# Reordered start-up transposes and a redistributed final RMS norm (scatter order, square scratch, split mean, output order)

A Trainium2 kernel in raw Bass, reviewed for correctness before it was run.

## The reference

~~~python
import jax, jax.numpy as jnp
from jax import lax
import numpy as np
D_MODEL = 1024
BATCH = 1
SEQ = 512
DEPTH = 1
HEAD_DIM = 64
A_Q_HEADS = 8
A_KV_HEADS = 2
A_GROUP = A_Q_HEADS // A_KV_HEADS
B_GROUPS = ((128, 1), (512, 4), (2048, 16))
B_HEADS_PER_GROUP = 4
B_HEADS = B_HEADS_PER_GROUP * len(B_GROUPS)
GRID_W = 64
ROPE_THETA = 10000.0
Q_BLOCK = 128
N_EXPERTS = 16
EXPERT_FF = 1024
EC_CAPACITY_FACTOR = 2
NORM_EPS = 1e-6
NEG_INF = -1e30
A_Q_W = A_Q_HEADS * HEAD_DIM
A_KV_W = A_KV_HEADS * HEAD_DIM
B_W = B_HEADS * HEAD_DIM
B_OUT_W = B_HEADS_PER_GROUP * HEAD_DIM
N_IN = A_Q_W + 2 * A_KV_W + 3 * B_W + 2 * D_MODEL
kernel_name = "hybrid_gqa2drope_dilated_alibi_ecmoe"
def rms_norm(x, g):
    xf = x.astype(jnp.float32)
    y = xf * lax.rsqrt(jnp.mean(xf * xf, axis=-1, keepdims=True) + NORM_EPS)
    return (y * g.astype(jnp.float32)).astype(x.dtype)
def axial_rope_tables(seq):
    rows = seq // GRID_W
    row_id = jnp.repeat(jnp.arange(rows, dtype=jnp.float32), GRID_W)
    col_id = jnp.tile(jnp.arange(GRID_W, dtype=jnp.float32), rows)
    half = HEAD_DIM // 2
    inv_freq = 1.0 / (ROPE_THETA ** (jnp.arange(0, half, 2, dtype=jnp.float32) / half))
    ang_r = row_id[:, None] * inv_freq[None, :]
    ang_c = col_id[:, None] * inv_freq[None, :]
    return (jnp.cos(ang_r)[:, None, :], jnp.sin(ang_r)[:, None, :],
            jnp.cos(ang_c)[:, None, :], jnp.sin(ang_c)[:, None, :])
def _rotate(x, cos, sin):
    n = x.shape[-1] // 2
    x1, x2 = x[..., :n], x[..., n:]
    return jnp.concatenate([x1 * cos - x2 * sin, x2 * cos + x1 * sin], axis=-1)
def apply_axial_rope(x, tables):
    cos_r, sin_r, cos_c, sin_c = tables
    xf = x.astype(jnp.float32)
    half = HEAD_DIM // 2
    out = jnp.concatenate([_rotate(xf[..., :half], cos_r, sin_r),
                           _rotate(xf[..., half:], cos_c, sin_c)], axis=-1)
    return out.astype(x.dtype)
def axial_gqa_attention(q, k, v, q_g, k_g):
    bsz, seq, _ = q.shape
    q = rms_norm(q.reshape(bsz, seq, A_Q_HEADS, HEAD_DIM), q_g)
    k = rms_norm(k.reshape(bsz, seq, A_KV_HEADS, HEAD_DIM), k_g)
    v = v.reshape(bsz, seq, A_KV_HEADS, HEAD_DIM)
    tables = axial_rope_tables(seq)
    q = apply_axial_rope(q, tables) * (HEAD_DIM ** -0.5)
    k = apply_axial_rope(k, tables)
    q = q.reshape(bsz, seq, A_KV_HEADS, A_GROUP, HEAD_DIM)
    def block(s0):
        qb = lax.dynamic_slice_in_dim(q, s0, Q_BLOCK, axis=1)
        s = jnp.einsum('bqkgd,bskd->bkgqs', qb, k).astype(jnp.float32)
        p = jax.nn.softmax(s, axis=-1).astype(v.dtype)
        return jnp.einsum('bkgqs,bskd->bqkgd', p, v)
    starts = jnp.arange(seq // Q_BLOCK, dtype=jnp.int32) * Q_BLOCK
    o = lax.map(block, starts)
    return jnp.moveaxis(o, 0, 1).reshape(bsz, seq, A_Q_W)
def dilated_window_attention(q, k, v):
    bsz, seq, _ = q.shape
    n_g = len(B_GROUPS)
    q = q.reshape(bsz, seq, n_g, B_HEADS_PER_GROUP, HEAD_DIM) * (HEAD_DIM ** -0.5)
    k = k.reshape(bsz, seq, n_g, B_HEADS_PER_GROUP, HEAD_DIM)
    v = v.reshape(bsz, seq, n_g, B_HEADS_PER_GROUP, HEAD_DIM)
    qs = [q[:, :, gi] for gi in range(n_g)]
    ks = [k[:, :, gi] for gi in range(n_g)]
    vs = [v[:, :, gi] for gi in range(n_g)]
    slopes = jnp.exp2(-8.0 * jnp.arange(1, B_HEADS + 1, dtype=jnp.float32) / B_HEADS)
    slopes = slopes.reshape(n_g, B_HEADS_PER_GROUP)
    def block(s0):
        t = s0 + jnp.arange(Q_BLOCK, dtype=jnp.int32)
        outs, lses = [], []
        for gi, (window, dil) in enumerate(B_GROUPS):
            n_side = window // (2 * dil)
            off = np.arange(-n_side, n_side + 1, dtype=np.int32) * dil
            idx = t[:, None] + jnp.asarray(off)[None, :]
            valid = (idx >= 0) & (idx < seq)
            idxc = jnp.clip(idx, 0, seq - 1)
            qb = lax.dynamic_slice_in_dim(qs[gi], s0, Q_BLOCK, axis=1)
            kg = ks[gi][:, idxc]
            vg = vs[gi][:, idxc]
            s = jnp.einsum('bqhd,bqkhd->bhqk', qb, kg).astype(jnp.float32)
            s = s - slopes[gi][:, None, None] * jnp.abs(jnp.asarray(off, jnp.float32))[None, None, :]
            s = jnp.where(valid[None, None], s, NEG_INF)
            lse = jax.nn.logsumexp(s, axis=-1)
            p = jnp.exp(s - lse[..., None]).astype(vg.dtype)
            outs.append(jnp.einsum('bhqk,bqkhd->bqhd', p, vg))
            lses.append(lse)
        w = jax.nn.softmax(jnp.stack(lses, axis=0), axis=0)
        w = jnp.swapaxes(w, 2, 3)[..., None]
        o = jnp.sum(jnp.stack(outs, axis=0).astype(jnp.float32) * w, axis=0)
        return o.astype(v.dtype)
    starts = jnp.arange(seq // Q_BLOCK, dtype=jnp.int32) * Q_BLOCK
    o = lax.map(block, starts)
    return jnp.moveaxis(o, 0, 1).reshape(bsz, seq, B_OUT_W)
def expert_choice_swiglu(h, w_router, w_gate, w_up, w_down):
    bsz, seq, dm = h.shape
    cap = EC_CAPACITY_FACTOR * seq // N_EXPERTS
    aff = jax.nn.softmax(jnp.einsum('bsd,de->bse', h, w_router).astype(jnp.float32), axis=-1)
    g, idx = lax.top_k(jnp.swapaxes(aff, 1, 2), cap)
    xin = jax.vmap(lambda hb, ib: hb[ib])(h, idx)
    a = jnp.einsum('becd,edf->becf', xin, w_gate)
    u = jnp.einsum('becd,edf->becf', xin, w_up)
    y = jnp.einsum('becf,efd->becd', jax.nn.silu(a) * u, w_down) * g[..., None].astype(h.dtype)
    return jax.vmap(lambda ib, yb: jnp.zeros((seq, dm), yb.dtype).at[ib.reshape(-1)].add(yb.reshape(-1, dm)))(idx, y)
def setup_inputs(seed: int = 0) -> dict:
    key = jax.random.key(seed)
    ks = jax.random.split(key, 16)
    f32 = jnp.float32
    nrm = lambda k, shape, fan_in: jax.random.normal(k, shape, f32) * (fan_in ** -0.5)
    gain = lambda k, shape: 1.0 + 0.02 * jax.random.normal(k, shape, f32)
    return {
        "x": jax.random.normal(ks[0], (BATCH, SEQ, D_MODEL), f32),
        "norm1_g": gain(ks[1], (DEPTH, D_MODEL)),
        "w_in": nrm(ks[2], (DEPTH, D_MODEL, N_IN), D_MODEL),
        "b_gates": 0.1 * jax.random.normal(ks[3], (DEPTH, 2 * D_MODEL), f32),
        "q_norm_g": gain(ks[4], (DEPTH, HEAD_DIM)),
        "k_norm_g": gain(ks[5], (DEPTH, HEAD_DIM)),
        "w_o_a": nrm(ks[6], (DEPTH, A_Q_W, D_MODEL), A_Q_W),
        "w_o_b": nrm(ks[7], (DEPTH, B_OUT_W, D_MODEL), B_OUT_W),
        "w_out": nrm(ks[8], (DEPTH, D_MODEL, D_MODEL), D_MODEL),
        "norm2_g": gain(ks[9], (DEPTH, D_MODEL)),
        "w_router": nrm(ks[10], (DEPTH, D_MODEL, N_EXPERTS), D_MODEL),
        "w_gate": nrm(ks[11], (DEPTH, N_EXPERTS, D_MODEL, EXPERT_FF), D_MODEL),
        "w_up": nrm(ks[12], (DEPTH, N_EXPERTS, D_MODEL, EXPERT_FF), D_MODEL),
        "w_down": nrm(ks[13], (DEPTH, N_EXPERTS, EXPERT_FF, D_MODEL), EXPERT_FF),
        "normf_g": gain(ks[14], (D_MODEL,)),
    }
def reference(x, norm1_g, w_in, b_gates, q_norm_g, k_norm_g, w_o_a, w_o_b, w_out,
              norm2_g, w_router, w_gate, w_up, w_down, normf_g):
    splits = np.cumsum([A_Q_W, A_KV_W, A_KV_W, B_W, B_W, B_W, D_MODEL])
    for l in range(DEPTH):
        h = rms_norm(x, norm1_g[l])
        z = jnp.einsum('bsd,dn->bsn', h, w_in[l])
        qa, ka, va, qb, kb, vb, ga, gb = jnp.split(z, splits, axis=-1)
        gate_a = jax.nn.sigmoid(ga + b_gates[l, :D_MODEL])
        gate_b = jax.nn.sigmoid(gb + b_gates[l, D_MODEL:])
        ya = jnp.einsum('bsc,cd->bsd', axial_gqa_attention(qa, ka, va, q_norm_g[l], k_norm_g[l]), w_o_a[l])
        yb = jnp.einsum('bsc,cd->bsd', dilated_window_attention(qb, kb, vb), w_o_b[l])
        x = x + jnp.einsum('bsc,cd->bsd', gate_a * ya + gate_b * yb, w_out[l])
        x = x + expert_choice_swiglu(rms_norm(x, norm2_g[l]), w_router[l], w_gate[l], w_up[l], w_down[l])
    return rms_norm(x, normf_g)
_drawn_inputs = setup_inputs
def setup_inputs(seed=0):
    import zlib
    import numpy as np
    out = dict(_drawn_inputs(seed))
    spreads = {}
    factors = {'norm1_g': 7.175,
     'b_gates': 7.675,
     'q_norm_g': 8.0,
     'k_norm_g': 8.0,
     'norm2_g': 3.278,
     'normf_g': 2.876}
    for name, (base, spread) in spreads.items():
        noise = np.random.default_rng([zlib.crc32(name.encode()), seed]).standard_normal(out[name].shape)
        drawn = base * np.exp(spread * noise) if base else spread * noise
        out[name] = __import__('jax').numpy.asarray(drawn.astype(out[name].dtype))
    for name, factor in factors.items():
        out[name] = (out[name] * factor).astype(out[name].dtype)
    return out
~~~

## The kernel before

This version passed the check below.

Parts that the change does not touch are left out, as marked.

~~~python
import math
from contextlib import ExitStack
import numpy as np
import concourse.bass as bass
from concourse import mybir
ALU = mybir.AluOpType
ACT = mybir.ActivationFunctionType
F32 = mybir.dt.float32
F32R = mybir.dt.float32r
AX = mybir.AxisListType.X
P = 128
SEQ = 512
D = 1024
NT = SEQ // P
KC = D // P
HD = 64
A_HEADS, A_KV = 8, 2
B_GROUPS = ((128, 1), (512, 4), (2048, 16))
NG = len(B_GROUPS)
B_HPG = 4
B_HEADS = NG * B_HPG
A_Q_W, A_KV_W, B_W = A_HEADS * HD, A_KV * HD, B_HEADS * HD
NE = 16
FF = 1024
CAP = 2 * SEQ // NE
EPS = 1e-6
GRID_W = 64
ROPE_THETA = 10000.0
FAR = 1e32
HUGE = 3e38
KIB = 1024
COL_A = 0
COL_BQ = A_Q_W + 2 * A_KV_W
COL_BK = COL_BQ + B_W
COL_BV = COL_BK + B_W
COL_GA = COL_BV + B_W
COL_GB = COL_GA + D
RING = 4
SLOTS = 16
FIRST_PARTED, LAST_PARTED = range(8, 14), range(92, 96)
SCALE = HD ** -0.5
SLOPES = [2.0 ** (-8.0 * (i + 1) / B_HEADS) for i in range(B_HEADS)]
# ... lines 43 to 50 left out
def encoder_block(nc, x, norm1_g, w_in, b_gates, q_norm_g, k_norm_g, w_o_a, w_o_b, w_out, norm2_g,
# ... lines 52 to 60 left out
    OA, OB = A_Q_W // P, B_HPG * HD // P
# ... lines 62 to 105 left out
    LANES = 32 + NE
# ... lines 107 to 124 left out
    HALF = KC // 2
    PART = HALF // 2
    wide_slot = [sb(f"wslot{i}", [HALF * D], kib) for i, kib in
                 enumerate((W0 + 32, 0, 16, W0 + 48, 32, 64, W0 + 64, W0 + 80))]
    wslot = [wide[:, PART * D * i:PART * D * (i + 1)].rearrange("p (k n) -> p k n", n=D)
             for wide in wide_slot for i in range(2)]
# ... lines 131 to 133 left out
    xn_raw = sb("xn_raw", [3, SEQ], 56)
    y_hi = sb("y_hi", [D], 48, F32R)
    y_lo = sb("y_lo", [D], 52, F32R)
    give = sb("give", [2, SEQ], 56, F32R)
    actT = sb("actT", [2, NT, P], 60)
    xinT = sb("xinT", [KC, 2 * CAP], 96)
    pick = sb("pick", [NT, 2, CAP], 100, F32R)
    act = sb("act", [2, SEQ], 105.5)
    xin_next = sb("xin_next", [SEQ], 102)
    slot_aff = sb("slot_aff", [2, 2], 109.5)
    sum_hi = sb("sum_hi", [3, D], W0, F32R)
    sum_lo = sb("sum_lo", [3, D], W0 + 16, F32R)
    ident_r = sb("ident_r", [P], W0 + 12, F32R)
    gf = sb("gf", [D], 100)
    fin = sb("fin", [NT, D], W0)
    g2 = small[:, 8:16]
    g2_rows = small[:, 192:200]
    bg = small[:, 16:32]
    ssq, rstd = small[:, 32:36], small[:, 36:40]
    neg_half = small[:, 40:80]
    ssqA, rstdA = small[:, 80:120], small[:, 120:160]
    nmax, rsum, rinv = small[:, 160:164], small[:, 164:168], small[:, 168:172]
    smax, ssum, sinv = small[:, 172:176], small[:, 176:180], small[:, 180:184]
    ssq_half = small[:, 184:192]
    gq, gk = sb("gq", [HD], W0 + 70), sb("gk", [HD], W0 + 70.25)
    with ExitStack() as ctx:
        def sem(name):
            return ctx.enter_context(nc.semaphore(name))
        psum = ctx.enter_context(nc.psum_tensor("psum", [P, 8, 512], F32))
        bank = [psum[:, i, :] for i in range(8)]
        scores_two = [psum[:, 2 * i:2 * i + 2, :].rearrange("p b n -> p (b n)")[:, 0:SEQ + 2 * P]
# ... lines 165 to 183 left out
        sumsq_done = sem("sumsq_done")
        ms_done = sem("ms_done")
        rstd_done = sem("rstd_done")
        x_normed = sem("x_normed")
# ... lines 188 to 253 left out
        act_done = sem("act_done")
        act_turned = sem("act_turned")
        actT_done = sem("actT_done")
        slots_gathered = sem("slots_gathered")
        slot_aff_done = sem("slot_aff_done")
        ident_r_done = sem("ident_r_done")
        sum_hi_done = sem("sum_hi_done")
        sum_lo_done = sem("sum_lo_done")
        y_hi_done = sem("y_hi_done")
        y_lo_done = sem("y_lo_done")
        scattered = sem("scattered")
        added = sem("added")
        ssq3 = sem("ssq3")
        ssq3_summed = sem("ssq3_summed")
        rstd3 = sem("rstd3")
        fin_done = sem("fin_done")
        out_written = sem("out_written")
        groups = [("tok", kind, p, c) for kind in "av" for p in range(3) for c in range(NT)]
        groups += [("col",) + s for s in strips if s[0] in "qk"]
        groups += [("gate", j, b) for j in range(KC) for b in range(2)]
        groups += [("res", p, c) for p in (0, 1) for c in range(NT)]
        groups += [("res", p, c) for p, c in ((2, 0), (2, 1), (3, 0), (3, 1), (2, 2), (3, 2), (2, 3), (3, 3))]
        g_at = {g: n for n, g in enumerate(groups)}
        bank_of = [n % 4 for n, g in enumerate(groups) if g[0] == "tok"]
        bank_of += [3, 5, 3, 5, 3, 5, 3] + [6, 0, 1, 2, 3] + [6, 6] + [i % 4 for i in range(2 * KC - 2)]
        bank_of += [i % 4 for i in range(2 * NT)] + [i % 2 for i in range(2 * NT)]
        logit_bank = (2, 3, 2, 3)
        by_act = [g[0] in ("tok", "gate") for g in groups]
        NA = A_HEADS * NT
        N_RES = D // P // 2 * NT
        RES0 = g_at[("res", 0, 0)]
        N_COL = 2 * NG * 2
        N_TOK = 6 * NT
# ... lines 287 to 296 left out
        HALVES = [(w, h, e) for e in range(2) for h in range(2) for w in (w_gate, w_up)]
        HALVES += [(w_down, h, e) for e in range(2) for h in range(2)]
        PAIRS = NE // 2
# ... lines 300 to 307 left out
        N_PARTS = 2 * len(HALVES) * PAIRS
# ... lines 309 to 319 left out
            own = [n for n in tenants[place_of(m)] if n <= m and (n % 2 == 0 or parted(n // 2))]
            eng.wait_ge(w_slot_in[place_of(m)], 16 * len(own))
        col_groups = [g for g in groups if g[0] == "col"]
        N_COL_A = 2 * NG + 1
        A_LEAD = 3
        A_FILL = [min(N_COL_A * KC, A_LEAD + 2 + (i + 1) * (N_COL_A * KC - A_LEAD - 2) // (NA - 2)) for i in range(NA)]
        B_FILL = ([2, 3, 4, 5, 6, 8, 8, 8], [3, 6, 8, 8, 11, 14, 16, 16])
        def filled_at(plan, g):
            return next(i for i, steps in enumerate(plan) if steps >= KC * (g + 1))
        def q_of(hp, hh, g):
            if hp and g == 0:
                return qB_next[:, hh, :]
            if hp and g == 1:
                return (oT_hi, oT_lo)[hh][:, OA + 1, :]
            return qB[:, g, hh, :]
        LAST_PIECES = [(0, 0), (2, 0), (0, 1), (2, 1), (1, 0), (3, 0), (1, 1), (3, 1)]
        LAST_TILES = [0, 2, 1, 3]
        SUM_BANKS = {0: 0, 1: 2, 3: 6}
        SUM_TILES = list(SUM_BANKS)
        def sum_of(c, f):
            return bank[SUM_BANKS[c] + f] if c in SUM_BANKS else x2[:, c, SEQ * f:SEQ * f + SEQ]
        def wait_sum(eng, c, f):
            if c in SUM_BANKS:
                eng.wait_ge(scattered, 8 * (PAIRS - 1) + LAST_PIECES.index((c, f)) + 1)
            else:
                eng.wait_ge(added, 8 * (PAIRS - 1) + f + 1)
        LOW_BY_POOL = [(3, 0), (2, 1), (3, 1)]
        def xin_count(p, f):
            return 2 * p + f + 2
        def wait_split(eng, n):
            eng.wait_ge(w_split, n + 1)
        def parts_of(n):
# ... lines 352 to 367 left out
        def _(sp):
            def load_x(c):
                sp.dma_start(x_in[:, c, :], x_t[:, c, :]).then_inc(x_tile_in[c], 16)
            def load_strip(n):
                s = strips[n]
                if n >= RING:
                    wait_split(sp, n - RING)
                raw = w_raw[:, n % RING]
                done = w_raw_in[n % RING]
                if s[0] == "wo":
                    cols = slice(P * s[1], P * (s[1] + 1))
                    sp.dma_start(raw[:, 0:OA, :], w_oa_k[:, :, cols]).then_inc(done, 16)
                    sp.dma_start(raw[:, OA:OA + OB, :], w_ob_k[:, :, cols]).then_inc(done, 16)
                    return
                if s[0] == "out":
                    sp.dma_start(raw, w_out_k[:, :, P * s[1]:P * (s[1] + 1)]).then_inc(done, 16)
                    return
                if s[0] == "q":
# ... lines 386 to 388 left out
                else:
                    col = {"a": COL_A, "v": COL_BV, "ga": COL_GA, "gb": COL_GB}[s[0]] + P * s[1]
                sp.dma_start(raw, w_in_k[:, :, col:col + P]).then_inc(done, 16)
            def rows_of(half):
                p, entry = divmod(half, len(HALVES))
                matrix, h, e = HALVES[entry]
                return matrix[0, 2 * p + e].rearrange("(h p k) n -> h p (k n)", h=2, p=P)[h]
            def load_part(m):
                n = PART * D
                place = place_of(m)
                wait_place_free(sp, m)
                sp.dma_start(wslot[place][:, :, :].rearrange("p k n -> p (k n)"),
                             rows_of(m // 2)[:, n * (m % 2):n * (m % 2) + n]).then_inc(w_slot_in[place], 16)
            def load_half(half):
                if parted(half):
                    load_part(2 * half)
                    load_part(2 * half + 1)
                    return
                wait_place_free(sp, 2 * half)
                wait_place_free(sp, 2 * half + 1)
                place = place_of(2 * half)
                sp.dma_start(wide_slot[place // 2][:, :], rows_of(half)).then_inc(w_slot_in[place], 16)
            load_x(0)
            for n in range(len(strips)):
# ... lines 413 to 416 left out
                if strips[n] == ("wo", 2):
                    sp.wait_ge(pv_done, OA + OB)
                    load_half(0)
                if strips[n] == ("out", 5):
                    sp.wait_ge(branch_done, 2 * KC)
                    for c in range(NT):
                        sp.dma_start(x2[:, c, :], x_t[:, c, :]).then_inc(x_again_in[c], 16)
                    sp.wait_ge(proj_done, g_at[("gate", KC - 1, 1)] + 1)
                    load_half(1)
            load_half(2)
            sp.wait_ge(m_lo_done, KC)
            load_half(3)
            wait_split(sp, len(strips) - 1)
            load_half(4)
            sp.wait_ge(proj_done, len(groups))
            for half in range(5, len(HALVES) * PAIRS):
                load_half(half)
            for n in range(2 * NT):
                c, f = LAST_TILES[n // 2], n % 2
                cols = slice(SEQ * f, SEQ * f + SEQ)
                sp.wait_ge(fin_done, n + 1)
                sp.dma_start(out_t[:, c, cols], fin[:, c, cols]).then_inc(out_written, 16)
            sp.wait_ge(out_written, 16 * 2 * NT)
        @block.gpsimd
        def _(pool):
            pool.memset(neg_half, -0.5).then_inc(neg_half_set, 1)
            pool.memset(aff_wide[:, :, NE:2 * NE], 0.0).then_inc(masks_set, 1)
            pool.wait_ge(neg_half_set, 1)
            def power(sums, into, n, width, counted, done, first):
                pool.tensor_scalar(into, sums, 1.0 / width, EPS, ALU.mult, ALU.add).then_inc(counted, 1)
                pool.wait_ge(counted, first + 1)
                pool.tensor_tensor(into, into, neg_half[:, 0:n], ALU.pow).then_inc(done, 1)
            def rstd_of_x(c):
                pool.wait_ge(sumsq_done, c + 1)
                power(ssq[:, c:c + 1], rstd[:, c:c + 1], 1, D, ms_done, rstd_done, c)
            for c in range(NT):
                rstd_of_x(c)
            w = A_HEADS + A_KV
            for c in range(NT):
                pool.wait_ge(a_sumsq, c + 1)
                power(ssqA[:, w * c:w * c + w], rstdA[:, w * c:w * c + w], w, HD, a_ms, a_rstd, c)
            for c in range(NT):
                pool.wait_ge(sumsq2, c + 1)
                if c == NT - 1:
                    pool.wait_ge(sumsq2, NT + 1)
                    pool.tensor_tensor(ssq[:, c:c + 1], ssq[:, c:c + 1], ssq_half[:, 0:1], ALU.add)\
                        .then_inc(ssq2_summed, 1)
                    pool.wait_ge(ssq2_summed, 1)
                power(ssq[:, c:c + 1], rstd[:, c:c + 1], 1, D, ms_done, rstd2, NT + c)
            pool.wait_ge(logits_done, NT)
            pool.memset(all_rows[:, :].bitcast(F32), 1.0).then_inc(masks_set, 1)
            pool.memset(later[:, 0:1].bitcast(F32), 0.0).then_inc(masks_set, 1)
            pool.memset(same_row[:, :, :, 0], 0.0).then_inc(masks_set, 1)
            pool.memset(same_row[:, :, :, 1:NT], 1.0).then_inc(masks_set, 1)
            for n, (c, h) in enumerate(LOW_BY_POOL):
                pool.wait_ge(xn_copied, n + 1)
                cols = slice(SEQ * h, SEQ * h + SEQ)
                pool.tensor_tensor(xn_lo[:, c, cols], xn_raw[:, n, :], xn_hi[:, c, cols].bitcast(F32),
                                   ALU.subtract).then_inc(xn_lo_pool, 1)
            for i, c in enumerate(LAST_TILES):
                pool.wait_ge(ssq3, 2 * i + 2)
                pool.tensor_tensor(ssq[:, c:c + 1], ssq_half[:, 2 * c:2 * c + 1], ssq_half[:, 2 * c + 1:2 * c + 2],
                                   ALU.add).then_inc(ssq3_summed, 1)
                pool.wait_ge(ssq3_summed, i + 1)
                power(ssq[:, c:c + 1], rstd[:, c:c + 1], 1, D, ms_done, rstd3, 2 * NT + i)
        @block.scalar
        def _(act_):
            act_.dma_start(ident[:, :], identity).then_inc(ident_in, 16)
            act_.dma_start(g1_row[0:1, :], norm1_g).then_inc(g1_in, 16)
            def square_x(c):
                act_.wait_ge(x_tile_in[c], 16)
                if c:
                    act_.wait_ge(sumsq_done, c)
                act_.activation(squares[:, :], x_in[:, c, :], ACT.Square,
                                accum_out=ssq[:, c:c + 1]).then_inc(sumsq_done, 1)
            def high_hT(c):
                act_.wait_ge(x_turned, c + 1)
                act_.activation(hT_hi[:, :, P * c:P * c + P], turned_two[c % 2], ACT.Copy).then_inc(hT_hi_done, 1)
            def split_hi(n):
                arrived = sum(2 if t[0] == "wo" else 1 for t in strips[n % RING:n + 1:RING])
                act_.wait_ge(w_raw_in[n % RING], 16 * arrived)
                if n >= RING:
                    wait_used(act_, n - RING)
                raw, hi, _ = parts_of(n)
                act_.activation(hi, raw, ACT.Copy).then_inc(w_hi_done, 1)
            square_x(0)
            split_hi(0)
# ... lines 504 to 523 left out
            def read_tok(kind, p, c):
# ... lines 525 to 530 left out
                elif p < 2:
                    act_.activation(zA[:, c, 4 * p:4 * p + 4, :], src.rearrange("p (h d) -> p h d", d=HD),
                                    ACT.Copy).then_inc(proj_read_act, 1)
                else:
                    act_.activation(zA[:, c, 8:10, :], src[:, 0:P].rearrange("p (h d) -> p h d", d=HD), ACT.Copy)
                    act_.activation(vA[:, c, :], src[:, P:2 * P], ACT.Copy).then_inc(proj_read_act, 1)
            def read_turned(c):
                for b in range(3):
# ... lines 539 to 545 left out
                    else:
                        dst = kA[:, :, :, cols].rearrange("p k v i -> p (k v) i")
                        act_.activation(dst, src, ACT.Copy).then_inc(a_turned_read, 1)
            for kind, p in (("a", 0), ("a", 1), ("a", 2), ("v", 0), ("v", 1)):
                for c in range(NT):
# ... lines 551 to 579 left out
            def read_o(i):
                act_.wait_ge(pv_done, i + 1)
                act_.activation(oT_hi[:, i, :], tp[2][:, :], ACT.Copy).then_inc(o_hi_done, 1)
            def high_col(g, hh):
                _, kind, grp, hp = col_groups[g]
# ... lines 585 to 651 left out
            for j in range(KC):
# ... lines 653 to 663 left out
                act_.wait_ge(merged, j + 1)
                act_.activation(mT_hi[:, j, :], m_a[:, :], ACT.Copy).then_inc(m_hi_done, 1)
            split_hi(at[("wo", KC - 1)] + RING)
            for n in range(len(strips) - RING, len(strips)):
                split_hi(n)
            def square_x2(n, c, p, cols, into):
                tile_summed(act_, c, p)
                if n:
                    act_.wait_ge(sumsq2, n)
                act_.activation(squares2[:, cols], x2[:, c, cols], ACT.Square, accum_out=into).then_inc(sumsq2, 1)
            def square_tile(c):
                square_x2(c, c, 3, slice(0, D), ssq[:, c:c + 1])
# ... lines 676 to 690 left out
            def high_xn(c):
                act_.wait_ge(rstd2, c + 1)
                act_.activation(xn_hi[:, c, :].rearrange("p (h k i) -> p h k i", h=2, k=HALF),
                                x2[:, c, :].rearrange("p (h i k) -> p h k i", h=2, k=HALF), ACT.Copy,
                                scale=rstd[:, c:c + 1]).then_inc(xn_hi_done, 1)
            for step, c in ((square_tile, 0), (square_tile, 1), (read_h2, 0), (read_h2, 1), (high_xn, 0),
                            (high_xn, 1), (square_tile, 2), (route_exp, 0), (read_h2, 2), (route_exp, 1),
# ... lines 698 to 701 left out
            for n, (c, h) in enumerate(LOW_BY_POOL):
                cols = slice(SEQ * h, SEQ * h + SEQ)
                act_.activation(xn_raw[:, n, :].rearrange("p (k i) -> p k i", k=HALF),
                                x2[:, c, cols].rearrange("p (i k) -> p k i", k=HALF), ACT.Copy,
                                scale=rstd[:, c:c + 1]).then_inc(xn_copied, 1)
            act_.wait_ge(aff_done, NT)
            act_.activation(aff_parts[:, :, :, 0], aff[:, :, :], ACT.Copy).then_inc(aff_hi_done, 1)
            def high_sum(c):
                act_.wait_ge(added, 8 * (PAIRS - 2) + 2 * c + 2)
                act_.activation(sum_hi[:, SUM_TILES.index(c), :], x2[:, c, :], ACT.Copy).then_inc(sum_hi_done, 1)
            def read_first_xin(n):
                act_.wait_ge(gathered, n + 1)
                act_.activation(xin_next[:, 2 * P * n:2 * P * n + 2 * P], bank[6 + n][:, 0:2 * P], ACT.Copy)\
                    .then_inc(xin_read, 1)
            def read_xin(p, f):
                act_.wait_ge(gathered, xin_count(p, f))
                act_.wait_ge(xin_turned, xin_count(p, f) - 1)
                act_.activation(xin_next[:, :], bank[6 + f][:, :], ACT.Copy).then_inc(xin_read, 1)
            def sigmoid(i):
                wait_part_used(act_, part_at(i // 2, w_gate, 1, i % 2, HALF - 1))
# ... lines 722 to 724 left out
            def read_act(i):
                act_.wait_ge(act_turned, i + 1)
                act_.activation(actT[:, i % 2, :, :],
                                bank[2 * (i % 2)][:, :].rearrange("p (k i) -> p k i", i=P),
                                ACT.Copy).then_inc(actT_done, 1)
            def high_y(p, e):
                wait_part_used(act_, part_at(p, w_down, 1, e, HALF - 1))
                if p and e == 0:
                    act_.wait_ge(added, 8 * p)
                for f in range(2):
                    act_.activation(y_hi[CAP * e:CAP * e + CAP, SEQ * f:SEQ * f + SEQ],
                                    bank[4 + e][CAP * f:CAP * f + CAP, :], ACT.Copy).then_inc(y_hi_done, 1)
            read_first_xin(0)
            read_first_xin(1)
            read_xin(0, 1)
            for p in range(PAIRS):
                if p == PAIRS - 1:
                    act_.wait_ge(give_turned, PAIRS)
                    act_.dma_start(gf[:, :], normf_g.partition_broadcast(P)).then_inc(gf_in, 16)
                    act_.activation(ident_r[:, :], ident[:, :], ACT.Copy).then_inc(ident_r_done, 1)
                    high_sum(0)
                    high_sum(1)
                sigmoid(2 * p)
                if p == PAIRS - 1:
                    high_sum(3)
                read_act(2 * p)
                sigmoid(2 * p + 1)
                read_act(2 * p + 1)
                high_y(p, 0)
                if p + 1 < PAIRS:
                    read_xin(p + 1, 0)
                    read_xin(p + 1, 1)
                high_y(p, 1)
            for c in LAST_TILES:
                for f in range(2):
                    cols = slice(SEQ * f, SEQ * f + SEQ)
                    wait_sum(act_, c, f)
                    act_.activation(fin[:, c, cols], sum_of(c, f), ACT.Square,
                                    accum_out=ssq_half[:, 2 * c + f:2 * c + f + 1]).then_inc(ssq3, 1)
        @block.tensor
        def _(pe):
            def split_product(out_, k, n_k, stat, mov):
                (s_hi, s_lo), (m_hi, m_lo) = stat, mov
                pe.matmul(out_, s_hi, m_hi, start=(k == 0), stop=False)
                pe.matmul(out_, s_hi, m_lo, start=False, stop=False)
                return pe.matmul(out_, s_lo, m_hi, start=False, stop=(k == n_k - 1))
            def keep_clock(n, into=tp[1]):
                for _ in range(n):
                    pe.matmul(into[:, 0:P], ident[:, :], ident[:, :], start=True, stop=True)
            def turn_x(c):
                pe.wait_ge(x_normed, c + 1)
                if c >= 2:
                    pe.wait_ge(hT_lo_done, c - 1)
                for k in range(KC):
                    t = pe.transpose(turned_two[c % 2][:, k, :], x_in[:, c, P * k:P * k + P], ident[:, :])
                t.then_inc(x_turned, 1)
            def pp_take(n):
                before = [m for m in range(n) if bank_of[m] == bank_of[n]]
                if before:
                    m = before[-1]
                    if by_act[m]:
                        pe.wait_ge(proj_read_act, sum(by_act[:m + 1]))
                    else:
                        pe.wait_ge(proj_read_dve, m + 1 - sum(by_act[:m + 1]))
            def tok_steps(group, n0, act_parts, k0, k1, parts_done=None):
                n, c = g_at[group], group[-1]
# ... lines 791 to 794 left out
                s = n0 % RING
                cols = slice(P * c, P * c + P)
                for k in range(k0, k1):
                    if parts_done is not None:
# ... lines 799 to 828 left out
                            k_parts[:, c % 2, i // 2, i % 2:i % 2 + 2, :]
                        t = pe.transpose(tp[n % 4][:, P * i:P * i + P],
                                         src.rearrange("p a d -> p (a d)").bitcast(F32), ident[:, :])
                    t.then_inc(a_turned, 1)
            hT = (hT_hi, hT_lo)
            def first_group(c):
                s = at[("a", 0)]
                n, cols = g_at[("tok", "a", 0, c)], slice(P * c, P * c + P)
                into = bank[bank_of[n]][:, 0:2 * P]
                pe.wait_ge(w_hi_done, s + 2)
                pe.wait_ge(hT_hi_done, c + 1)
                if c >= 2:
                    pe.wait_ge(x_normed, NT)
                for k in range(KC):
                    pe.matmul(into, hT_hi[:, k, cols], w_hi[:, s:s + 2, k, :], start=(k == 0), stop=False)
                wait_split(pe, s)
                wait_split(pe, s + 1)
                for k in range(KC):
                    pe.matmul(into, hT_hi[:, k, cols], w_lo[:, s:s + 2, k, :], start=False, stop=False)
                if c + 1 < NT:
                    turn_x(c + 1)
                pe.wait_ge(hT_lo_done, c + 1)
                for k in range(KC):
                    mm = pe.matmul(into, hT_lo[:, k, cols], w_hi[:, s:s + 2, k, :], start=False, stop=(k == KC - 1))
                mm.then_inc(proj_done, 1)
            pe.wait_ge(ones_set, 1)
            for _ in range(10):
                pe.matmul(bank[1][:, 0:P], ones[:, :], ones[:, :], start=True, stop=True)
            pe.wait_ge(g1_in, 16)
            for f in range(2):
                mm = pe.matmul(bank[2 + f][:, :], ones[0:1, :], g1_row[0:1, SEQ * f:SEQ * f + SEQ],
                               start=True, stop=True)
            mm.then_inc(g1_spread, 1)
            pe.wait_ge(ident_in, 16)
            keep_clock(7, bank[1])
            turn_x(0)
            keep_clock(8, bank[1])
            for c in range(NT):
                first_group(c)
            for kind, p in (("a", 1), ("a", 2), ("v", 0), ("v", 1)):
                for c in range(NT):
                    tok_group(("tok", kind, p, c), at[(kind, 2 * p)], hT)
            turn_a(0)
            tok_group(("tok", "v", 2, 0), at[("v", 4)], hT)
            tok_group(("tok", "v", 2, 1), at[("v", 4)], hT)
            turn_a(1)
            tok_group(("tok", "v", 2, 2), at[("v", 4)], hT)
            turn_a(2)
            tok_group(("tok", "v", 2, 3), at[("v", 4)], hT)
            turn_a(3)
            def scores_a(u):
                h, c = divmod(u, NT)
                if u >= 3:
# ... lines 882 to 886 left out
            def scores_b(u):
                head, c = divmod(u - NA, NT)
                cols = slice(P * c, P * c + P)
                if u >= NA + 2:
                    pe.wait_ge(nmax_done, u - 1)
# ... lines 892 to 1069 left out
            pe.matmul(bank[1][:, NE:2 * NE], all_rows[:, :], within[:, 0, :, NT - 1], start=False, stop=True,
                      skip_group_check=True).then_inc(route_turned, 1)
            def gather_slots(p, into):
                pe.wait_ge(pick_done, NT + p)
                if p:
# ... lines 1075 to 1106 left out
            def turn_xin(p, f):
# ... lines 1108 to 1110 left out
                t.then_inc(xin_turned, 1)
            def turn_pick(p, into):
                for c in range(NT):
                    t = pe.transpose(into[:, P * c:P * c + P],
# ... lines 1115 to 1194 left out
            def between_gates(p):
                def first(step):
                    if step == 1:
                        turn_first_xin(1)
# ... lines 1199 to 1271 left out
        def _(dve):
# ... lines 1273 to 1278 left out
            def norm_x(c):
                dve.wait_ge(rstd_done, c + 1)
                dve.wait_ge(g1_spread, 1)
                dve.scalar_tensor_tensor(x_in[:, c, :], x_in[:, c, :], rstd[:, c:c + 1], g1_wide,
                                         ALU.mult, ALU.mult).then_inc(x_normed, 1)
            def low_hT(c):
                dve.wait_ge(hT_hi_done, c + 1)
# ... lines 1286 to 1315 left out
            NH = A_HEADS + A_KV
# ... lines 1317 to 1319 left out
            for c in range(NT):
# ... lines 1321 to 1325 left out
                settle(dve.tensor_tensor(t1[:, :, :], zA[:, c], zA[:, c], ALU.mult))
                dve.tensor_reduce(ssqA[:, NH * c:NH * c + NH], t1[:, :, :], AX, ALU.add).then_inc(a_sumsq, 1)
            dve.wait_ge(a_sumsq, NT)
            for c in range(NT):
# ... lines 1330 to 1359 left out
            def norm_probs(u, width):
                dve.wait_ge(exp_done, u + 1)
                settle(dve.reciprocal(column(rinv, u), column(rsum, u)))
                p = probs_of(u)[:, 0:width]
                dve.tensor_scalar(p, p, column(rinv, u), None, ALU.mult).then_inc(probs_normed, 1)
            def low_o(i):
                dve.wait_ge(o_hi_done, i + 1)
# ... lines 1367 to 1437 left out
            for j in range(KC):
# ... lines 1439 to 1451 left out
                dve.wait_ge(gates_used, 2 * (j + 1))
                dve.tensor_tensor(m_a[:, :], m_a[:, :], m_b[:, :], ALU.add).then_inc(merged, 1)
                if j < KC - 1:
                    split_lo(at[("wo", j)] + RING)
# ... lines 1456 to 1459 left out
            def add_residual(p, c):
# ... lines 1461 to 1464 left out
                part = x2[:, c, 2 * P * p:2 * P * (p + 1)]
                dve.tensor_tensor(part, part, bank[bank_of[n]][:, 0:2 * P], ALU.add).then_inc(proj_read_dve, 1)
            def read_h2(c, n=None, k0=HALF, k1=KC):
                dve.wait_ge(x2_turned, c + 1 if n is None else n)
# ... lines 1469 to 1473 left out
            def route_max(c):
# ... lines 1475 to 1477 left out
                dve.tensor_scalar(logit[:, c, :], bank[logit_bank[c]][:, 0:NE], smax[:, c:c + 1], rstd[:, c:c + 1],
                                  ALU.add, ALU.mult).then_inc(smax_done, 1)
            def route_norm(c):
                dve.wait_ge(sexp_done, c + 1)
# ... lines 1482 to 1484 left out
            def low_xn(c, h):
                dve.wait_ge(xn_hi_done, c + 1)
                cols = slice(SEQ * h, SEQ * h + SEQ)
                dve.scalar_tensor_tensor(xn_lo[:, c, cols].rearrange("p (k i) -> p k i", k=HALF),
                                         x2[:, c, cols].rearrange("p (i k) -> p k i", k=HALF), rstd[:, c:c + 1],
                                         xn_hi[:, c, cols].rearrange("p (k i) -> p k i", k=HALF).bitcast(F32),
                                         ALU.mult, ALU.subtract).then_inc(xn_lo_done, 1)
            dve.wait_ge(router_in, 16 * 2)
            dve.wait_ge(gains_in, 16 * 3)
            dve.tensor_tensor(w_rt[:, :, :], w_rt[:, :, :], g2.unsqueeze(2).to_broadcast([P, KC, NE]),
                              ALU.mult).then_inc(w_rt_scaled, 1)
            for p in range(2):
                for group in groups[RES0 + NT * p:RES0 + NT * p + NT]:
# ... lines 1498 to 1547 left out
            flat = [t[:, :, :, :].rearrange("p a e c -> p (a e c)") for t in (same_row, above, within)]
            dve.tensor_tensor_scan(flat[2], flat[0], flat[1], 0.0, ALU.mult, ALU.add).then_inc(within_done, 1)
            dve.wait_ge(within_done, 1)
            dve.wait_ge(route_turned, 3)
# ... lines 1552 to 1589 left out
            def activate(i):
                a = act[:, i % 2, :]
                dve.wait_ge(sig_done, i + 1)
                dve.tensor_tensor(a, a, bank[2 * (i % 2)][:, :], ALU.mult).then_inc(silu_half, 1)
                dve.wait_ge(silu_half, i + 1)
                wait_part_used(dve, part_at(i // 2, w_up, 1, i % 2, HALF - 1))
                if i % 2 == 0:
                    dve.wait_ge(slot_aff_done, 4 * (i // 2 + 1))
                dve.scalar_tensor_tensor(a, a, slot_aff[:, i // 2 % 2, i % 2:i % 2 + 1], bank[2 * (i % 2) + 1][:, :],
                                         ALU.mult, ALU.mult).then_inc(act_done, 1)
            def low_y(p, e):
                for f in range(2):
                    dve.wait_ge(y_hi_done, 4 * p + 2 * e + f + 1)
                    rows, cols = slice(CAP * e, CAP * e + CAP), slice(SEQ * f, SEQ * f + SEQ)
                    dve.tensor_tensor(y_lo[rows, cols], bank[4 + e][CAP * f:CAP * f + CAP, :],
                                      y_hi[rows, cols].bitcast(F32), ALU.subtract).then_inc(y_lo_done, 1)
            def add(p, tiles=range(NT)):
                for n in range(2 * tiles[0], 2 * tiles[-1] + 2):
                    c, f = divmod(n, 2)
                    dve.wait_ge(scattered, 8 * p + n + 1)
                    part = x2[:, c, SEQ * f:SEQ * f + SEQ]
                    dve.tensor_tensor(part, part, bank[6 + f][:, :], ALU.add).then_inc(added, 1)
            for c in range(NT):
                make_pick(0, [c])
# ... lines 1614 to 1621 left out
            for p in range(PAIRS):
                if p:
                    add(p - 1)
                if p + 1 < PAIRS:
                    make_pick(p + 1)
                activate(2 * p)
                if p == PAIRS - 1:
                    for n, c in enumerate(SUM_TILES):
                        dve.wait_ge(sum_hi_done, n + 1)
                        dve.tensor_tensor(sum_lo[:, n, :], x2[:, c, :], sum_hi[:, n, :].bitcast(F32), ALU.subtract)\
                            .then_inc(sum_lo_done, 1)
                activate(2 * p + 1)
                low_y(p, 0)
                if p + 1 < PAIRS:
                    read_slots(p + 1, bank[1])
                    for f in range(2):
                        read_turned_xin(p + 1, f)
                    read_give(p + 1, bank[3])
                low_y(p, 1)
            for f in range(2):
                part = x2[:, 2, SEQ * f:SEQ * f + SEQ]
                dve.wait_ge(scattered, 8 * (PAIRS - 1) + LAST_PIECES.index((2, f)) + 1)
                dve.tensor_tensor(part, part, bank[4 + f][:, :], ALU.add).then_inc(added, 1)
            dve.wait_ge(gf_in, 16)
            for i, c in enumerate(LAST_TILES):
                dve.wait_ge(rstd3, i + 1)
                for f in range(2):
                    cols = slice(SEQ * f, SEQ * f + SEQ)
                    wait_sum(dve, c, f)
                    dve.scalar_tensor_tensor(fin[:, c, cols], sum_of(c, f), rstd[:, c:c + 1], gf[:, cols],
                                             ALU.mult, ALU.mult).then_inc(fin_done, 1)
_INS = ["x", "norm1_g", "w_in", "b_gates", "q_norm_g", "k_norm_g", "w_o_a", "w_o_b", "w_out", "norm2_g",
        "w_router", "w_gate", "w_up", "w_down", "normf_g"]
def shape_constants():
    f = np.float32
    token = NT * np.arange(P)[:, None] + np.arange(NT)[None, :]
    half = HD // 2
    inv_freq = f(1.0) / (f(ROPE_THETA) ** (np.arange(0, half, 2, dtype=f) / f(half)))
    rope = np.zeros((P, 2, NT, 2, 2, HD // 4), f)
    for a, coord in enumerate((token // GRID_W, token % GRID_W)):
        angle = coord.astype(f)[..., None] * inv_freq
        rope[:, 0, :, a, :, :] = np.cos(angle)[:, :, None, :]
# ... lines 1664 to 1677 left out
    slots = np.tile(np.arange(1, CAP + 1, dtype=f), (P, 1))
    return {"identity": np.eye(P, dtype=f), "rope": rope.reshape(P, 2, NT, HD), "distance": distance,
            "slots": slots}
def kernel(**inputs):
# ... lines 1682 to 1686 left out
    for name, a in given.items():
        arrays[f"in_{name}"] = a
        args[name] = nc.dram_tensor(f"in_{name}", a.shape, mybir.dt.from_np(a.dtype), kind="ExternalInput").ap()
    out = nc.dram_tensor("out", (1, SEQ, D), F32, kind="ExternalOutput").ap()
# ... lines 1691 to 1694 left out
~~~

## The change

The change shortens both ends of the kernel. At the start, the TensorEngine turns token tiles 1, 2 and 3 earlier and issues fewer clock-keeping matmuls. At the end, the last scatter finishes tile 0 first, and the squares go to a scratch `junk` so that `fin` is free for results. The Pool folds the two half-sums of squares into the mean as they arrive. Tile 0 is gained on the VectorEngine and scaled on the ScalarEngine, and output pieces leave in the expected order of completion.

~~~diff
--- before.py
+++ after.py
@@ -145,8 +145,9 @@
     sum_lo = sb("sum_lo", [3, D], W0 + 16, F32R)
     ident_r = sb("ident_r", [P], W0 + 12, F32R)
     gf = sb("gf", [D], 100)
     fin = sb("fin", [NT, D], W0)
+    junk = sb("junk", [2, SEQ], 48)
     g2 = small[:, 8:16]
     g2_rows = small[:, 192:200]
     bg = small[:, 16:32]
     ssq, rstd = small[:, 32:36], small[:, 36:40]
@@ -265,8 +266,10 @@
         added = sem("added")
         ssq3 = sem("ssq3")
         ssq3_summed = sem("ssq3_summed")
         rstd3 = sem("rstd3")
+        gained = sem("gained")
+        fin_act_done = sem("fin_act_done")
         fin_done = sem("fin_done")
         out_written = sem("out_written")
         groups = [("tok", kind, p, c) for kind in "av" for p in range(3) for c in range(NT)]
         groups += [("col",) + s for s in strips if s[0] in "qk"]
@@ -331,10 +334,11 @@
                 return qB_next[:, hh, :]
             if hp and g == 1:
                 return (oT_hi, oT_lo)[hh][:, OA + 1, :]
             return qB[:, g, hh, :]
-        LAST_PIECES = [(0, 0), (2, 0), (0, 1), (2, 1), (1, 0), (3, 0), (1, 1), (3, 1)]
-        LAST_TILES = [0, 2, 1, 3]
+        LAST_PIECES = [(0, 0), (0, 1), (1, 0), (1, 1), (2, 0), (2, 1), (3, 0), (3, 1)]
+        LAST_TILES = [0, 1, 3, 2]
+        OUT_PIECES = [(1, 0), (1, 1), (3, 0), (0, 0), (0, 1), (3, 1), (2, 0), (2, 1)]
         SUM_BANKS = {0: 0, 1: 2, 3: 6}
         SUM_TILES = list(SUM_BANKS)
         def sum_of(c, f):
             return bank[SUM_BANKS[c] + f] if c in SUM_BANKS else x2[:, c, SEQ * f:SEQ * f + SEQ]
@@ -430,12 +434,14 @@
             load_half(4)
             sp.wait_ge(proj_done, len(groups))
             for half in range(5, len(HALVES) * PAIRS):
                 load_half(half)
-            for n in range(2 * NT):
-                c, f = LAST_TILES[n // 2], n % 2
+            for n, (c, f) in enumerate(OUT_PIECES):
                 cols = slice(SEQ * f, SEQ * f + SEQ)
-                sp.wait_ge(fin_done, n + 1)
+                if c == 0:
+                    sp.wait_ge(fin_act_done, f + 1)
+                else:
+                    sp.wait_ge(fin_done, sum(t > 0 for t, _ in OUT_PIECES[:n + 1]))
                 sp.dma_start(out_t[:, c, cols], fin[:, c, cols]).then_inc(out_written, 16)
             sp.wait_ge(out_written, 16 * 2 * NT)
         @block.gpsimd
         def _(pool):
@@ -445,8 +451,15 @@
             def power(sums, into, n, width, counted, done, first):
                 pool.tensor_scalar(into, sums, 1.0 / width, EPS, ALU.mult, ALU.add).then_inc(counted, 1)
                 pool.wait_ge(counted, first + 1)
                 pool.tensor_tensor(into, into, neg_half[:, 0:n], ALU.pow).then_inc(done, 1)
+            def two_part_power(first_sum, second_sum, into, summed, n, begun, b, counted, done, first):
+                pool.tensor_scalar(first_sum, first_sum, 1.0 / D, EPS, ALU.mult, ALU.add).then_inc(begun, 1)
+                pool.wait_ge(begun, b)
+                pool.wait_ge(summed, n)
+                pool.tensor_scalar(into, second_sum, 1.0 / D, first_sum, ALU.mult, ALU.add).then_inc(counted, 1)
+                pool.wait_ge(counted, first + 1)
+                pool.tensor_tensor(into, into, neg_half[:, 0:1], ALU.pow).then_inc(done, 1)
             def rstd_of_x(c):
                 pool.wait_ge(sumsq_done, c + 1)
                 power(ssq[:, c:c + 1], rstd[:, c:c + 1], 1, D, ms_done, rstd_done, c)
             for c in range(NT):
@@ -473,13 +486,11 @@
                 cols = slice(SEQ * h, SEQ * h + SEQ)
                 pool.tensor_tensor(xn_lo[:, c, cols], xn_raw[:, n, :], xn_hi[:, c, cols].bitcast(F32),
                                    ALU.subtract).then_inc(xn_lo_pool, 1)
             for i, c in enumerate(LAST_TILES):
-                pool.wait_ge(ssq3, 2 * i + 2)
-                pool.tensor_tensor(ssq[:, c:c + 1], ssq_half[:, 2 * c:2 * c + 1], ssq_half[:, 2 * c + 1:2 * c + 2],
-                                   ALU.add).then_inc(ssq3_summed, 1)
-                pool.wait_ge(ssq3_summed, i + 1)
-                power(ssq[:, c:c + 1], rstd[:, c:c + 1], 1, D, ms_done, rstd3, 2 * NT + i)
+                pool.wait_ge(ssq3, 2 * i + 1)
+                two_part_power(ssq_half[:, 2 * c:2 * c + 1], ssq_half[:, 2 * c + 1:2 * c + 2], rstd[:, c:c + 1],
+                               ssq3, 2 * i + 2, ssq3_summed, i + 1, ms_done, rstd3, 2 * NT + i)
         @block.scalar
         def _(act_):
             act_.dma_start(ident[:, :], identity).then_inc(ident_in, 16)
             act_.dma_start(g1_row[0:1, :], norm1_g).then_inc(g1_in, 16)
@@ -754,14 +765,22 @@
                 if p + 1 < PAIRS:
                     read_xin(p + 1, 0)
                     read_xin(p + 1, 1)
                 high_y(p, 1)
+            n_square = 0
             for c in LAST_TILES:
                 for f in range(2):
-                    cols = slice(SEQ * f, SEQ * f + SEQ)
                     wait_sum(act_, c, f)
-                    act_.activation(fin[:, c, cols], sum_of(c, f), ACT.Square,
+                    if n_square >= 2:
+                        act_.wait_ge(ssq3, n_square - 1)
+                    n_square += 1
+                    act_.activation(junk[:, f, :], sum_of(c, f), ACT.Square,
                                     accum_out=ssq_half[:, 2 * c + f:2 * c + f + 1]).then_inc(ssq3, 1)
+            act_.wait_ge(gained, 2)
+            act_.wait_ge(rstd3, 1)
+            for f in range(2):
+                cols = slice(SEQ * f, SEQ * f + SEQ)
+                act_.activation(fin[:, 0, cols], fin[:, 0, cols], ACT.Copy, scale=rstd[:, 0:1]).then_inc(fin_act_done, 1)
         @block.tensor
         def _(pe):
             def split_product(out_, k, n_k, stat, mov):
                 (s_hi, s_lo), (m_hi, m_lo) = stat, mov
@@ -840,14 +859,16 @@
                 if c >= 2:
                     pe.wait_ge(x_normed, NT)
                 for k in range(KC):
                     pe.matmul(into, hT_hi[:, k, cols], w_hi[:, s:s + 2, k, :], start=(k == 0), stop=False)
+                if c == 0:
+                    turn_x(1)
                 wait_split(pe, s)
                 wait_split(pe, s + 1)
                 for k in range(KC):
                     pe.matmul(into, hT_hi[:, k, cols], w_lo[:, s:s + 2, k, :], start=False, stop=False)
-                if c + 1 < NT:
-                    turn_x(c + 1)
+                if c == 1:
+                    turn_x(3)
                 pe.wait_ge(hT_lo_done, c + 1)
                 for k in range(KC):
                     mm = pe.matmul(into, hT_lo[:, k, cols], w_hi[:, s:s + 2, k, :], start=False, stop=(k == KC - 1))
                 mm.then_inc(proj_done, 1)
@@ -859,12 +880,14 @@
                 mm = pe.matmul(bank[2 + f][:, :], ones[0:1, :], g1_row[0:1, SEQ * f:SEQ * f + SEQ],
                                start=True, stop=True)
             mm.then_inc(g1_spread, 1)
             pe.wait_ge(ident_in, 16)
-            keep_clock(7, bank[1])
+            keep_clock(4, bank[1])
             turn_x(0)
             keep_clock(8, bank[1])
-            for c in range(NT):
+            first_group(0)
+            turn_x(2)
+            for c in range(1, NT):
                 first_group(c)
             for kind, p in (("a", 1), ("a", 2), ("v", 0), ("v", 1)):
                 for c in range(NT):
                     tok_group(("tok", kind, p, c), at[(kind, 2 * p)], hT)
@@ -1637,14 +1660,21 @@
                     for f in range(2):
                         read_turned_xin(p + 1, f)
                     read_give(p + 1, bank[3])
                 low_y(p, 1)
+            dve.wait_ge(gf_in, 16)
+            for f in range(2):
+                cols = slice(SEQ * f, SEQ * f + SEQ)
+                wait_sum(dve, 0, f)
+                dve.wait_ge(ssq3, f + 1)
+                dve.tensor_tensor(fin[:, 0, cols], sum_of(0, f), gf[:, cols], ALU.mult).then_inc(gained, 1)
             for f in range(2):
                 part = x2[:, 2, SEQ * f:SEQ * f + SEQ]
                 dve.wait_ge(scattered, 8 * (PAIRS - 1) + LAST_PIECES.index((2, f)) + 1)
                 dve.tensor_tensor(part, part, bank[4 + f][:, :], ALU.add).then_inc(added, 1)
-            dve.wait_ge(gf_in, 16)
             for i, c in enumerate(LAST_TILES):
+                if c == 0:
+                    continue
                 dve.wait_ge(rstd3, i + 1)
                 for f in range(2):
                     cols = slice(SEQ * f, SEQ * f + SEQ)
                     wait_sum(dve, c, f)
~~~

## The check

The check is the build for the chip, then a run in the instruction-level simulator with its race detector on. The run must end, and the outputs must be finite and agree with the reference within bounds. The ways it can end:

A. it passes
B. a data race: two accesses to the same memory (SBUF, PSUM or DRAM) that nothing orders, a PSUM bank conflict among them
C. a semaphore race: a wait that different increments can meet, or an increment or clear that is not ordered with a wait and can change what the wait sees
D. deadlock or hang: instructions wait on each other for ever, whether the build finds the cycle, the simulator stops, or the run times out
E. NaN or inf turns up in an output or on the way
F. wrong values: finite, but they differ from the reference by more than the check allows
G. a read of memory that was never written or still holds another tile's data, or an access out of bounds
H. the build refuses the kernel: no space, an operand or instruction that the hardware rules do not allow, or a check of the builder such as low-precision accumulation
I. the chip stops the program with an error

## The review, before the run

**Square scratch against the last scatter (least trusted).** `junk = sb("junk", [2, SEQ], 48)` covers 48 to 52 KiB of each partition. `y_hi = sb("y_hi", [D], 48, F32R)` covers the same 4 KiB, and `junk[:, f, :]` is exactly `y_hi[:, SEQ*f:SEQ*f+SEQ]`.

`high_y` on ScalarE writes `y_hi`. DVE `low_y` reads it, and so does the PE scatter. Each output tile takes its own columns of `give`, but half `f` of `y_hi` serves all four tiles.

With `PAIRS = 8`, the last pair moves `scattered` from 56 to 64. ScalarE's first square waits through `wait_sum(act_, 0, 0)` for 57, then writes `junk[:, 0, :]`. If each piece does its high and low matmuls together, (1,0), (2,0) and (3,0) still have to read `y_hi[:, 0:512]`. They raise `scattered` to 59, 61 and 63. The second square waits for 58 and overwrites the f=1 half, still needed by (1,1), (2,1) and (3,1).

No other wait in ScalarE's tail covers those reads. `ssq3 >= n_square - 1` orders only ScalarE's own writes to `junk`.

The old destination, `fin[:, c, cols]`, overlapped `sum_hi` and `ident_r`. The old order needed those read before the scatter.

The overlap is harmless only if all eight high-part matmuls precede the first increment of `scattered`. The scatter body is not shown. The old order started with (0,0), (2,0) and only then f=1. That suits a per-piece loop paced by `y_lo_done`. Tile 2's second half also needs bank 5, which `low_y(p, 1)` reads until the end, so a full high-first pass is less natural.

**DVE `low_y` against `junk`.** Its f=1 read should be finished by `scattered` 58, because piece (0,1) needs that `y_lo`. Safe.

**PSUM banks 0 and 1.** ScalarE squares them and DVE multiplies them by `gf`. `dve.wait_ge(ssq3, f + 1)` keeps the two engines apart, which the Trainium skill's PSUM page requires even for two reads. Tiles 1, 3 and 2 are separated by `rstd3`.

**`fin[:, 0]`.** DVE writes it and raises `gained` to 2. ScalarE waits for 2 and for `rstd3 >= 1`, then scales in place. The sync queue waits for `fin_act_done >= f + 1`. Safe.

**Output counts.** DVE finishes 1, 1, 3, 3, 2, 2. The waits on `fin_done` are 1, 2, 3, then 4, 5, 6, matching `OUT_PIECES`. Eight DMAs give 128 on `out_written`. Safe.

**Pool.** `begun` reaches i+1, `ssq3` reaches 2i+2 and `ms_done` reaches 9 to 12. Each in-place half has its own column of `ssq_half`. The result is (s0+s1)/D + EPS with EPS added once. Combining an immediate with a pointer scalar is a small build risk.

**Tail deadlock.** DVE's tile 0 work needs `ssq3` 1 and 2, which need only the scatter. The tile 2 adds precede every `rstd3` wait on DVE. ScalarE's final scaling comes after all its squares. No cycle.

**Start-up.** `x_turned` still rises in the order 0, 1, 2, 3. `turn_x(2)` needs `hT_lo_done >= 1`, already met after `first_group(0)`. `turn_x(3)` needs 2, which `first_group(1)` waits for anyway. The only new demand is `x_normed >= 4` before the second `proj_done`. A cycle would need `norm_x(3)` to depend on that group, which is unlikely. The `g1` banks stay guarded by `x_normed >= NT`.

**Numerics.** Multiplying by `gf` and then by `rstd` only changes rounding.

The unordered PE read of `y_hi` against the ScalarE write of `junk` is the strongest fault. A race detector would name it before any value comparison.

Chances: A 0.33, B 0.57, C 0.01, D 0.03, E 0.005, F 0.02, G 0.01, H 0.02, I 0.005.

Forecast: B.

## The result

The version read memory that it had not written, or went out of bounds.

~~~text
RuntimeError: Attempt to read data for sbuf tensor y_hi_122 (id: 79) accessed memory that's potentially conflicting with
  - junk_136 (line 64, 
~~~

## The repair

A later version passed the same check. Against the failing version:

~~~diff
--- before.py
+++ after.py
@@ -140,19 +140,19 @@
     pick = sb("pick", [NT, 2, CAP], 100, F32R)
     act = sb("act", [2, SEQ], 105.5)
     xin_next = sb("xin_next", [SEQ], 102)
     slot_aff = sb("slot_aff", [2, 2], 109.5)
     sum_hi = sb("sum_hi", [3, D], W0, F32R)
     sum_lo = sb("sum_lo", [3, D], W0 + 16, F32R)
     ident_r = sb("ident_r", [P], W0 + 12, F32R)
     gf = sb("gf", [D], 100)
     fin = sb("fin", [NT, D], W0)
-    junk = sb("junk", [2, SEQ], 48)
+    junk = sb("junk", [2, SEQ], 60)
     g2 = small[:, 8:16]
     g2_rows = small[:, 192:200]
     bg = small[:, 16:32]
     ssq, rstd = small[:, 32:36], small[:, 36:40]
     neg_half = small[:, 40:80]
     ssqA, rstdA = small[:, 80:120], small[:, 120:160]
     nmax, rsum, rinv = small[:, 160:164], small[:, 164:168], small[:, 168:172]
     smax, ssum, sinv = small[:, 172:176], small[:, 176:180], small[:, 180:184]
     ssq_half = small[:, 184:192]
~~~

## Why

**The fault.** Two tensors with different names occupy the same bytes while both are in use:

`y_hi = sb("y_hi", [D], 48, F32R)`
`junk = sb("junk", [2, SEQ], 48)`

The third argument is in KiB. `y_hi` holds 1024 four-byte elements, 4 KiB from 48 to 52. `junk` holds 2 × 512 four-byte elements, the same 4 KiB. So `junk[:, f, :]` lies exactly on `y_hi[:, SEQ*f:SEQ*f+SEQ]`.

**Order of events.** For the last pair, `p = 7`, ScalarE writes `y_hi` in `high_y`. The scatter that raises `scattered` from 56 to 64 then consumes it. ScalarE's first square runs after `wait_sum(act_, 0, 0)`. Tile 0 is in `SUM_BANKS`, so that waits for 8 × 7 + 0 + 1 = 57, one finished piece of eight. It then overwrites `y_hi[:, 0:512]`.

In the new `LAST_PIECES` the pieces (1, 0), (2, 0) and (3, 0) come third, fifth and seventh, at 59, 61 and 63. They need that half of `y_hi`. The second square waits for 58 and overwrites the other half, which (1, 1), (2, 1) and (3, 1) need. The other wait in the loop, `act_.wait_ge(ssq3, n_square - 1)`, orders only ScalarE's own reuse of `junk`.

The message fits: a read "for sbuf tensor y_hi_122" met memory conflicting with `junk_136`. Overlap of addresses alone is not what was refused. `xn_raw` (56 to 62) and `actT` (60 to 64) already overlapped in the version that passed. What was refused, as the message reads, is a read through `y_hi` after its bytes had gone to `junk`.

Before the change the squares went to `fin[:, c, cols]` at `W0`, not to `y_hi`. That earlier scratch let them start during the scatter.

**The repair.** It changes one line: `junk = sb("junk", [2, SEQ], 60)`. Between 48 and 64, the tensors printed for this stage then sit at 48–52 (`y_hi`), 52–56 (`y_lo`), 56–60 (`give`) and 60–64 (`junk`). The repaired version passed, so this line alone removes the failure.

It is a cure and not a silencing. The squares still start at 57 but no longer touch bytes that the scatter reads. The earlier tenant of those bytes is `actT`, `[2, NT, P]`, 4 KiB at 60. It is finished with by then: before writing `y_hi`, `high_y(p, e)` executes `wait_part_used(act_, part_at(p, w_down, 1, e, HALF - 1))` for each expert. By its name this waits for the down product that consumes `actT`; its body is left out. Those waits stand earlier in ScalarE's own program than the squares.

The new scatter order, `OUT_PIECES`, `two_part_power`, the gain on tile 0 and the reordered start-up transposes are all unchanged in the passing version. None of them had to change.

**Not settled.** The message is cut off, so neither the reading instruction nor any further conflicting tensor is printed. The scatter body is left out. A TensorE read for a later piece is the likely reader. A read in DVE `low_y` is less likely, since pieces (0, 0) and (0, 1) presumably need its `y_lo` results before 57 and 58.

## On a chip

Yes, if the chip's timing matches the simulator's: TensorE would read squares in place of the high part of the expert outputs for the later tiles and give finite wrong sums with no error. This rests on the code, where no wait holds the first squares (released at 57 to 60) back until all eight pieces are done, and on the Trainium skill's architecture page, which says that engines synchronise only through semaphores; no chip run is shown.

## The review in hindsight

The review named the cause and chose another letter. Its decisive step was `junk[:, f, :]` "is exactly `y_hi[:, SEQ*f:SEQ*f+SEQ]`", followed by counting the square's wait at 57 against pieces at 59, 61 and 63.

The step that went wrong is "A race detector would name it before any value comparison." That assumed the unordered pair would surface as a race, and left G at 0.01. The bytes have two names, `y_hi` and `junk`. Once a write through one name lands, a later read through the other is a read of memory that holds another tensor's data, and that check stops the program at the read. With the square released after one of eight pieces, the write could land before reads that still had to come, which pointed to that refusal.

One condition was too strict: "only if all eight high-part matmuls precede the first increment". The f=1 half is written only after 58, so its four high parts need only precede that count.

## What to carry to other kernels

When scratch is placed at a fixed address, list every tensor covering those bytes and find the last read of each. Then check that the scratch's writer waits for that read, and not merely for the first of several steps that share the operand. An operand shared by all pieces of a loop stays live until the last piece has read it, so a wait on the first piece does not by itself free it. When two names share bytes, a read through the old name after a write through the new one can be refused as a read of another tensor's data rather than reported as a race.
